# A change to a kernel

A Trainium2 kernel in Tile. Each change is traced through the code before it is run; then its result is given, and at the end why.

## The inputs

From the reference program:

~~~python
D_MODEL = 1024
BATCH = 1
SEQ = 512
DEPTH = 2
N_MIXERS = 2
SB_HEADS = 16
SB_HEAD_DIM = D_MODEL // SB_HEADS
Q_BLOCK = 128
HG_EXPAND = 128
HG_HEADS = D_MODEL // HG_EXPAND
HG_KEY_DIM = HG_EXPAND
HG_VAL_DIM = D_MODEL // HG_HEADS
HG_CHUNK = 64
D_FF = 4 * D_MODEL
N_SB = (DEPTH + N_MIXERS - 1) // N_MIXERS
N_HG = DEPTH // N_MIXERS
EPS = 1e-6
kernel_name = "stick_breaking_hgrn2_hybrid"
_drawn_inputs = setup_inputs
def setup_inputs(seed: int = 0) -> dict:
    key = jax.random.key(seed)
    ks = jax.random.split(key, 12)
    d_in = D_MODEL ** -0.5
    res = (2 * DEPTH) ** -0.5
    nrm = jax.random.normal
    return {
        "x": nrm(ks[0], (BATCH, SEQ, D_MODEL), jnp.float32),
        "norm_gains": 1.0 + 0.02 * nrm(ks[1], (DEPTH, 2, D_MODEL), jnp.float32),
        "sb_w_qkv": nrm(ks[2], (N_SB, D_MODEL, 3 * D_MODEL), jnp.float32) * d_in,
        "sb_q_gain": 1.0 + 0.02 * nrm(ks[3], (N_SB, SB_HEAD_DIM), jnp.float32),
        "sb_k_gain": 1.0 + 0.02 * nrm(ks[4], (N_SB, SB_HEAD_DIM), jnp.float32),
        "sb_w_o": nrm(ks[5], (N_SB, D_MODEL, D_MODEL), jnp.float32) * d_in * res,
        "hg_w_in": nrm(ks[6], (N_HG, D_MODEL, 4 * D_MODEL), jnp.float32) * d_in,
        "hg_lb_logits": 0.5 * nrm(ks[7], (N_HG, D_MODEL), jnp.float32),
        "hg_norm_gain": 1.0 + 0.02 * nrm(ks[8], (N_HG, HG_VAL_DIM), jnp.float32),
        "hg_w_o": nrm(ks[9], (N_HG, D_MODEL, D_MODEL), jnp.float32) * d_in * res,
        "mlp_w1": nrm(ks[10], (DEPTH, D_MODEL, D_FF), jnp.float32) * d_in,
        "mlp_w2": nrm(ks[11], (DEPTH, D_FF, D_MODEL), jnp.float32) * (D_FF ** -0.5) * res,
    }
def setup_inputs(seed=0):
    import zlib
    import numpy as np
    out = dict(_drawn_inputs(seed))
    spreads = {}
    factors = {'norm_gains': 3.02, 'sb_q_gain': 8.0, 'sb_k_gain': 8.0, 'hg_norm_gain': 8.0}
    for name, (base, spread) in spreads.items():
        noise = np.random.default_rng([zlib.crc32(name.encode()), seed]).standard_normal(out[name].shape)
        drawn = base * np.exp(spread * noise) if base else spread * noise
        out[name] = __import__('jax').numpy.asarray(drawn.astype(out[name].dtype))
    for name, factor in factors.items():
        out[name] = (out[name] * factor).astype(out[name].dtype)
    return out
~~~

## The kernel

This version passes the check below. Parts that the changes do not touch are left out, as marked.

~~~python
from contextlib import ExitStack
import concourse.bass as bass
import concourse.tile as tile
from concourse import mybir
from concourse.masks import make_identity
from concourse._compat import with_exitstack
F32 = mybir.dt.float32
F32R = mybir.dt.float32r
I32 = mybir.dt.int32
U8 = mybir.dt.uint8
AF = mybir.ActivationFunctionType
ALU = mybir.AluOpType
AX = mybir.AxisListType
P = 128
D = 1024
S = 512
KT = D // P
TT = S // P
EPS = 1e-6
SLAB = 256
FF = 4 * D
SB_DH = 64
SB_SCALE = 1.0 / SB_DH**0.5
LEVELS = [(2, 1), (8, 1), (32, 0)]
OWN = {2: 20, 8: 4, 32: 0}
def level_columns(H, skip):
    return P // (4 * H), [(4 - back) * H - skip for back in (1, 2, 3)]
COST = {F32: 4.0 / 2400, F32R: 1.0 / 2400}
AHEAD = 150
WARM = 9
LAG = {
    "st": 4.96,
    "bc": 4.0,
    "n": (9.76, 5.0),
    "q": (6.37, 9.0),
    "s0": 2.11,
    "s1": 6.83,
    "s": 2.36,
    "m0": 2.02,
    "u": 1.84,
    "m": 8.82,
    "o": 2.04,
    "head": [
        ("z", 0), 0.46, ("z", 1), 2.26, ("z", 2), 1.2, ("t", 0), ("z", 3), 1.5, ("t", 1), ("a", 0),
        1.54, ("t", 2), ("a", 1), 1.58, ("t", 3), ("a", 2), 1.37, ("a", 3),
    ],
}
@with_exitstack
def trunk(
    ctx: ExitStack,
    tc: tile.TileContext,
    x: bass.AP,
    norm_gains: bass.AP,
    sb_w_qkv: bass.AP,
    sb_q_gain: bass.AP,
    sb_k_gain: bass.AP,
    sb_w_o: bass.AP,
    hg_w_in: bass.AP,
    hg_lb_logits: bass.AP,
    hg_norm_gain: bass.AP,
    hg_w_o: bass.AP,
    mlp_w1: bass.AP,
    mlp_w2: bass.AP,
    level_masks: bass.AP,
    out: bass.AP,
):
    nc = tc.nc
    PSUM = bass.MemoryType.PSUM
    cp = ctx.enter_context(tc.tile_pool(name="cp", bufs=1))
    wp = ctx.enter_context(tc.tile_pool(name="wp", bufs=2))
    ap = ctx.enter_context(tc.tile_pool(name="ap", bufs=2))
    pp = ctx.enter_context(tc.tile_pool(name="pp", bufs=2, space=PSUM))
    BUFS = {
        "P": 16, "Q": 16, "X5": 2, "R4": 4, "B": 2, "qT": 13, "sn": 2, "AT": 3, "sq": 2, "bc": 1,
        "st": 6, "mx": 2, "rx": 2, "ss": 2, "mqk": 2, "tf": 4,
    }
    PB = {"mm": 2, "z": 2, "tr": 3, "av": 1}
    def sb(tag, shape=(P, S), dt=F32, name=None):
        return ap.tile(list(shape), dt, tag=tag, bufs=BUFS[tag], name=name or tag)
    def ps(tag, shape=(P, S), name=None):
        return pp.tile(list(shape), F32, tag=tag, bufs=PB[tag], name=name or f"ps_{tag}")
    def f(t):
        return t.bitcast(F32)
    class Task:
        def __init__(self, gen, ahead=0):
            self.gen, self.ahead = gen, ahead
            self.wake, self.after, self.done = 0.0, [], False
        def ready(self, now):
            return self.wake <= now and all(t.done for t in self.after)
        def step(self, now):
            try:
                with tc.high_priority(offset=self.ahead):
                    got = next(self.gen)
            except StopIteration:
                self.done = True
                return
            self.after = got if isinstance(got, list) else []
            self.wake = now() + (got if isinstance(got, float) else 0.0)
    class Line:
        def __init__(self, width):
            self.at, self.width, self.tasks = 0.0, width, []
        def now(self):
            return self.at
        def spawn(self, gen):
            t = Task(gen, AHEAD)
            self.tasks.append(t)
            return t
        def run(self, gen):
            main = Task(gen)
            while True:
                self.tasks = [t for t in self.tasks if not t.done]
                live = self.tasks[: self.width]
                if main.done and not live:
                    return
                some = [t for t in live if t.ready(self.at)]
                if some:
                    some[0].step(self.now)
                elif not main.done and main.ready(self.at):
                    main.step(self.now)
                else:
                    later = [t.wake for t in live if t.wake > self.at]
                    assert later, "no task can go on"
                    self.at = min(later)
    line = Line(3)
    def mm(o, lhsT, rhs, start, stop, **kw):
        n = rhs.shape[-1]
        nc.tensor.matmul(o, lhsT=lhsT, rhs=rhs, start=start, stop=stop, **kw)
        line.at += COST[rhs.dtype] * max(n, 64)
    def tr(o, in_):
        nc.tensor.transpose(o, in_, ident)
        line.at += 0.108
    def blk(t, n):
        return t[:, n * P : (n + 1) * P]
    ident = cp.tile([P, P], F32, name="ident")
    make_identity(nc, ident)
    ones = cp.tile([P, P], F32, name="ones")
    nc.vector.memset(ones, 1.0)
    ones_r = cp.tile([P, P], F32R, name="ones_r")
    nc.scalar.copy(ones_r, ones)
    rows = sb("AT", (40, P), name="rows")
    nc.sync.dma_start(out=rows[0:32, :], in_=norm_gains.rearrange("l j (k p) -> (l j k) p", p=P))
    nc.sync.dma_start(out=rows[32:40, :], in_=hg_lb_logits.rearrange("a (k p) -> (a k) p", p=P))
    warm = sb("sq", (P, 1), name="warm")
    nc.scalar.activation(out=warm, in_=ones[:, 0:1], func=AF.Sigmoid)
    cols = cp.tile([P, 40], F32, name="cols")
    def gain(layer, j, kt):
        c = (layer * 2 + j) * KT + kt
        return cols[:, c : c + 1]
    masks = cp.tile([P, level_masks.shape[1] - P // 2], U8, name="masks")
    pairs = cp.tile([P, P // 2], F32, name="pairs")
    gqk = cp.tile([P, SB_DH], F32, name="gqk")
    hgain = cp.tile([P, P], F32, name="hgain")
    lb = cp.tile([P, KT], F32, name="lb")
    oml = cp.tile([P, KT], F32, name="oml")
    later = cp.tile([P, S], F32, name="later")
    before = cp.tile([P, 2 * P], F32, name="before")
    nc.vector.memset(later, 0.0)
    nc.gpsimd.affine_select(
        out=later[:, 3 * P :], in_=later[:, 3 * P :], pattern=[[-1, P]], compare_op=ALU.is_gt,
        fill=1.0, base=0, channel_multiplier=1,
    )
    nc.vector.memset(before, 1.0)
    nc.gpsimd.affine_select(
        out=before[:, P:], in_=before[:, P:], pattern=[[1, P]], compare_op=ALU.is_gt,
        fill=0.0, base=0, channel_multiplier=-1,
    )
    def late_constants():
        nc.vector.tensor_mul(gqk, gq, gk)
        masks_i = sb("R4", (P, level_masks.shape[1]), I32, name="masks_i")
        nc.gpsimd.dma_start(out=masks_i, in_=level_masks)
        nc.gpsimd.tensor_copy(pairs, masks_i[:, 0 : P // 2])
        nc.gpsimd.tensor_copy(masks, masks_i[:, P // 2 :])
        lg = cols[:, 32:40]
        e0 = sb("st", (P, 32), name="e0")[:, :KT]
        e1 = sb("st", (P, 32), name="e1")[:, :KT]
        nc.vector.tensor_sub(lb, lg, lg)
        nc.scalar.activation(out=e0, in_=lb, func=AF.Sigmoid)
        nc.scalar.activation(out=e1, in_=lb, func=AF.Sigmoid, scale=-1.0)
        nc.vector.reciprocal(out=e1, in_=e1)
        nc.vector.tensor_mul(e0, e0, e1)
        nc.vector.reciprocal(out=e1, in_=e0)
        nc.vector.tensor_mul(e0, e0, e1)
        nc.vector.tensor_sub(lb, e0, e0)
        nc.vector.tensor_scalar(
            out=oml, in0=lb, scalar1=-1.0, scalar2=1.0, op0=ALU.mult, op1=ALU.add
        )
    def rsqrt(m, n, name):
        y = sb("st", (P, 32), name=f"{name}_y")[:, :n]
        a = sb("st", (P, 32), name=f"{name}_a")[:, :n]
        nc.vector.tensor_scalar(
            out=a.bitcast(I32), in0=m.bitcast(I32), scalar1=1, scalar2=None,
            op0=ALU.logical_shift_right,
        )
        nc.vector.tensor_scalar(
            out=y.bitcast(I32), in0=a.bitcast(I32), scalar1=-1.0, scalar2=float(0x5F3759DF),
            op0=ALU.mult, op1=ALU.add,
        )
        for _ in range(3):
            nc.vector.tensor_mul(a, y, y)
            nc.vector.scalar_tensor_tensor(
                out=a, in0=a, scalar=-0.5, in1=m, op0=ALU.mult, op1=ALU.mult
            )
            nc.vector.scalar_tensor_tensor(
                out=y, in0=a, scalar=1.5, in1=y, op0=ALU.add, op1=ALU.mult
            )
        return y
    def slab_halves(spec):
        w, r0, kt, c0, nc_ = spec
        hi = wp.tile([P, kt, nc_], F32R, tag="wh", bufs=2, name="wh")
        lo = wp.tile([P, kt, nc_], F32R, tag="wl", bufs=2, name="wl")
        h = kt // 2
        def load(a):
            raw = wp.tile([P, h, nc_], F32, tag="wr", bufs=3, name="wr")
            r = r0 + a * h * P
            nc.sync.dma_start(
                out=raw, in_=w[r : r + h * P, c0 : c0 + nc_].rearrange("(k p) c -> p k c", p=P)
            )
            return raw
        def split(a, raw):
            c = slice(a * h, (a + 1) * h)
            nc.scalar.copy(hi[:, c, :], raw)
            nc.vector.tensor_tensor(out=lo[:, c, :], in0=raw, in1=f(hi[:, c, :]), op=ALU.subtract)
        return hi, lo, load, split
    class Weights:
        def __init__(self, plan):
            self.plan, self.ready = list(plan), []
        def prepare(self):
            if self.plan:
                hi, lo, load, split = slab_halves(self.plan.pop(0))
                for a in range(2):
                    split(a, load(a))
                self.ready.append((hi, lo))
        def next(self):
            if not self.ready:
                self.prepare()
            got = self.ready.pop(0)
            self.prepare()
            return got
    def full(w, r0, c0):
        return (w, r0, KT, c0, SLAB)
    def half(w, r0, c0):
        return (w, r0, KT // 2, c0, 2 * SLAB)
    plan = []
    for g in range(4):
        plan += [full(sb_w_qkv[0], 0, n * D + g * SLAB) for n in range(3)]
    def plan_project(w):
        return [half(w, r, c) for r in (0, D // 2) for c in (0, D // 2)]
    def plan_mlp(layer):
        got = []
        for q in range(FF // D):
            got += [full(mlp_w1[layer], 0, q * D + c * SLAB) for c in range(4)]
            got += [full(mlp_w2[layer], q * D, c * SLAB) for c in range(4)]
        return got
    plan += plan_project(sb_w_o[0]) + plan_mlp(0)
    for hp in range(4):
        plan += [full(hg_w_in[0], 0, n * D + hp * SLAB) for n in range(4)]
    plan += plan_project(hg_w_o[0]) + plan_mlp(1)
    weights = Weights(plan)
    def gemm_w(o, wsl, j, acts, toks=slice(0, S)):
        hi, lo = wsl
        c = slice(j * P, (j + 1) * P)
        n = len(acts)
        for k in range(n):
            ah, al = acts[k]
            mm(o, hi[:, k, c], ah[:, toks], k == 0, False)
            mm(o, hi[:, k, c], al[:, toks], False, False)
            mm(o, lo[:, k, c], ah[:, toks], False, k == n - 1)
            yield
    def gemm_x(o, wsl, tt, acts, ks=range(KT)):
        hi, lo = wsl
        c = slice(tt * P, (tt + 1) * P)
        for k in ks:
            ah, al = acts[k]
            mm(o, ah[:, c], hi[:, k, :], k == 0, False)
            mm(o, ah[:, c], lo[:, k, :], False, False)
            mm(o, al[:, c], hi[:, k, :], False, k == KT - 1)
            yield
    def act_pair(tag, name):
        return sb(tag, dt=F32R, name=f"{name}h"), sb(tag, dt=F32R, name=f"{name}l")
    def split_out(p):
        oh, ol = act_pair("Q", "o")
        nc.scalar.copy(oh, p)
        nc.vector.tensor_tensor(out=ol, in0=p, in1=f(oh), op=ALU.subtract)
        return oh, ol
    xT = [cp.tile([P, S], F32, name=f"xT{k}") for k in range(KT)]
    class Norm:
        def __init__(self, layer, j):
            self.layer, self.j = layer, j
            self.acts, self.acc = [], None
        def split(self, k, src=None):
            src = xT[k] if src is None else src
            g = gain(self.layer, self.j, k)
            hi, lo = act_pair("P", "x")
            nc.scalar.activation(out=hi, in_=src, func=AF.Copy, scale=g)
            nc.vector.scalar_tensor_tensor(
                out=lo, in0=src, scalar=g, in1=f(hi), op0=ALU.mult, op1=ALU.subtract
            )
            self.acts.append((hi, lo))
        def add(self, k):
            self.split(k)
            if self.acc is None:
                self.acc = sb("bc", name="acc")
                nc.scalar.activation(out=self.acc, in_=xT[k], func=AF.Square)
            else:
                sq = sb("sq", name="sq")
                nc.scalar.activation(out=sq, in_=xT[k], func=AF.Square)
                nc.vector.tensor_add(self.acc, self.acc, sq)
        def sums(self):
            p = ps("tr", name="ps_st")
            for t in range(TT):
                mm(p[:, t : t + 1], blk(self.acc, t), ones[:, 0:1], True, True)
            return p[:, 0:TT]
        def stats(self, sums):
            m = sb("mx", (P, TT), name="mx")
            nc.vector.tensor_scalar(
                out=m, in0=sums, scalar1=1.0 / D, scalar2=EPS, op0=ALU.mult, op1=ALU.add
            )
            y = rsqrt(m, TT, "rx")
            r = sb("rx", (P, TT), name="rx")
            nc.vector.tensor_copy(r, y)
            return m, r
        def finish(self):
            yield LAG["st"]
            sums = self.sums()
            _, self.r = self.stats(sums)
            yield LAG["bc"]
            self.R = self.spread(self.r)
        def spread(self, r):
# ... lines 329 to 334 left out
                dg = sb("sq", dt=F32R, name="dg")
# ... lines 336 to 338 left out
            R = sb("bc", name="R")
            nc.scalar.copy(R, p)
            return R
    def attention(norm):
        acts = norm.acts
        outs = [None] * KT
        heads = []
        def evac(p, t0, n, which, dst, ss, sq=None):
            d = dst[:, t0 : t0 + n, :]
            sq = sb("sq", name="sqq") if sq is None else sq
# ... lines 349 to 362 left out
        wsl, xin, raws = start["w"], start["x"], start["raws"]
        first = [ps("mm"), ps("mm"), ps("z"), ps("z")]
        with tc.manual_schedule(
            engines={mybir.EngineType.Activation, mybir.EngineType.DVE}
        ):
            for c in range(5):
# ... lines 369 to 387 left out
                if c:
                    for k in (2 * c - 2, 2 * c - 1):
                        for t in range(TT):
                            yield from gemm_x(first[t][:, :SLAB], wsl, t, acts, [k])
        dst = sb("R4", (P, TT, SLAB), name="qk")
        ss0 = sb("ss", (P, 2, 4 * TT), name="ss")
        for t in range(TT):
            if t % 2 == 0:
                sq = sb("sq", name="sqq")
            evac(first[t][:, :SLAB], t, 1, 0, dst, ss0, sq[:, (t % 2) * SLAB : (t % 2 + 1) * SLAB])
        late_constants()
        for c in range(4):
            for t in range(TT):
                junk = sb("sn", (P, SLAB), name="junk")
                nc.scalar.activation(
                    out=junk, in_=xin[c][:, t, :], func=AF.Square, accum_out=ss[:, c, t : t + 1]
                )
        sums = sb("mqk", (P, 32), name="sums")[:, :TT]
        nc.vector.tensor_reduce(
            out=sums, in_=ss.rearrange("p c t -> p t c"), op=ALU.add, axis=AX.X
        )
        mx, r = norm.stats(sums)
        em = sb("mx", (P, TT), name="em")
        nc.vector.tensor_scalar_mul(em, mx, EPS)
        for g in range(4):
            ss = sb("ss", (P, 2, 4 * TT), name="ss") if g else ss0
            qk = [] if g else [dst]
            for which in range(len(qk), 2):
                dst = sb("R4", (P, TT, SLAB), name="qk")
                qk.append(dst)
                wsl = weights.next()
                for hf in range(2):
                    p = ps("mm" if g else "tr")
                    for u in range(2):
                        yield from gemm_x(p[:, u * SLAB : (u + 1) * SLAB], wsl, 2 * hf + u, acts)
                    evac(p, 2 * hf, 2, which, dst, ss)
            m = sb("mqk", (P, 32), name="mqk")
            for which in range(2):
                nc.vector.scalar_tensor_tensor(
                    out=m[:, 16 * which : 16 * which + 16].rearrange("p (t h) -> p t h", h=4),
                    in0=ss[:, which, :].rearrange("p (t h) -> p t h", h=4), scalar=1.0 / SB_DH,
                    in1=em[:, :, None].to_broadcast([P, TT, 4]), op0=ALU.mult, op1=ALU.add,
                )
            rq = rsqrt(m, 32, "rq")
            q, k = qk
            for which in range(2):
                v = qk[which].rearrange("p t (h d) -> p (t h) d", d=SB_DH)
                nc.vector.tensor_tensor(
                    out=v, in0=v,
                    in1=rq[:, 16 * which : 16 * which + 16, None].to_broadcast([P, 16, SB_DH]),
                    op=ALU.mult,
                )
            vs = []
            for pair in range(2):
                shared = {"po": None}
                ready = line.spawn(prepare_pair(q, k, pair, shared))
                for j in range(2):
                    heads.append(line.spawn(head(ready, vs, pair, j, shared, outs, 2 * g + pair)))
            wsl = weights.next()
            V = sb("B", (P, TT, SLAB), name="V")
            for hf in range(2):
                p = ps("mm")
                for u in range(2):
                    yield from gemm_x(p[:, u * SLAB : (u + 1) * SLAB], wsl, 2 * hf + u, acts)
                for u in range(2):
                    t = 2 * hf + u
                    nc.scalar.activation(
                        out=V[:, t, :], in_=p[:, u * SLAB : (u + 1) * SLAB], func=AF.Copy,
                        scale=r[:, t : t + 1],
                    )
            vs.append(V)
        return outs, heads
    live = {"sg": 0}
    def prepare_pair(q, k, pair, shared):
        yield LAG["n"][pair]
        pk = ps("tr", name="pk")
        for t in range(TT):
            tr(blk(pk, t), k[:, t, pair * P : (pair + 1) * P])
        pq = ps("tr", name="pq")
        for t in range(TT):
            tr(blk(pq, t), q[:, t, pair * P : (pair + 1) * P])
        halves = [slice(i * SB_DH, (i + 1) * SB_DH) for i in range(2)]
        kst = [sb("qT", dt=F32R, name="kst") for _ in range(2)]
        qh = [sb("qT", dt=F32R, name="qh") for _ in range(2)]
        ql = [sb("qT", dt=F32R, name="ql") for _ in range(2)]
        for i in range(2):
            own, other = halves[i], halves[1 - i]
            nc.gpsimd.memset(f(ql[i][other, :]), 0.0)
            nc.scalar.copy(kst[i][own, :], pk[own, :])
            nc.scalar.copy(qh[i][own, :], pq[own, :])
            nc.vector.tensor_tensor(
                out=kst[i][other, :], in0=pk[own, :], in1=f(kst[i][own, :]), op=ALU.subtract
            )
            nc.vector.tensor_tensor(
                out=ql[i][own, :], in0=pq[own, :], in1=f(qh[i][own, :]), op=ALU.subtract
            )
            nc.vector.tensor_copy(qh[i][other, :], f(qh[i][own, :]))
        shared.update(k=kst, q=qh, ql=ql, at=line.at)
    def head(ready, vs, pair, j, shared, outs, slot):
        yield [ready]
        yield max(0.01, shared["at"] + LAG["q"][j] - line.at)
        kst, qh, ql = shared["k"][j], shared["q"][j], shared["ql"][j]
        hc = (2 * pair + j) * SB_DH
        while live["sg"] >= BUFS["X5"]:
            yield 0.2
        live["sg"] += 1
        sg_all = sb("X5", (P, 10 * P), name="sg")
        A = [sg_all[:, T * (T + 1) // 2 * P : (T + 1) * (T + 2) // 2 * P] for T in range(TT)]
        def z_of(T):
            W = (T + 1) * P
            N = max(W, 2 * P)
            z = ps("z", name="z")
            mm(z[:, :N], blk(qh, T), kst[:, :N], True, False)
            mm(z[:, :N], blk(ql, T), kst[:, :N], False, True)
            sg = A[T]
            sn = sb("sn", name="sn")
            nc.scalar.activation(out=sn[:, :W], in_=z[:, :W], func=AF.Sigmoid, scale=-SB_SCALE)
            nc.scalar.activation(out=sg, in_=z[:, :W], func=AF.Sigmoid, scale=SB_SCALE)
            rev = sn[:, :W][:, ::-1]
            nc.vector.tensor_tensor_scan(
                out=rev, data0=rev, data1=later[:, S - W :][:, ::-1], initial=1.0,
                op0=ALU.mult, op1=ALU.max,
            )
            nc.vector.tensor_tensor(
                out=sg[:, : W - 1], in0=sg[:, : W - 1], in1=sn[:, 1:W], op=ALU.mult
            )
        at = [None] * TT
        def turn(T):
            W = (T + 1) * P
            p = ps("tr", name="pa")
            for b in range(T + 1):
                tr(blk(p, b), blk(A[T], b))
            at[T] = sb("AT", name="at")
            lead = W - P if T > 1 else 0
            if lead:
                nc.scalar.copy(at[T][:, :lead], p[:, :lead])
            nc.vector.tensor_mul(at[T][:, lead:W], p[:, lead:W], before[:, 2 * P - (W - lead) :])
        def apply(T):
            if shared["po"] is None:
                shared["po"] = ps("av", name="po")
            o = blk(shared["po"], T)[j * SB_DH : (j + 1) * SB_DH, :]
            for b in range(T + 1):
                mm(o, vs[0][:, b, hc : hc + SB_DH], blk(at[T], b), b == 0, b == T)
        for step in LAG["head"]:
            if isinstance(step, float):
                yield step
            else:
                kind, T = step
                while kind == "a" and not vs:
                    yield 0.5
                {"z": z_of, "t": turn, "a": apply}[kind](T)
                if step == ("t", TT - 1):
                    live["sg"] -= 1
        if j == 1:
            outs[slot] = split_out(shared["po"])
    def project(outs, tasks, norm):
        h = KT // 2
        for part in range(2):
            yield tasks[part]
            for c in range(2):
                wsl = weights.next()
                for j in range(4):
                    m = 4 * c + j
                    p = ps("mm")
                    yield from gemm_w(p, wsl, j, outs[part * h : (part + 1) * h])
                    nc.vector.tensor_add(xT[m], xT[m], p)
                    if part:
                        norm.add(m)
    def two(wsl, acts):
        got = [ps("z"), ps("z")]
        for j in range(2):
            yield from gemm_w(got[j], wsl, j, acts)
        return got
    def mlp(norm, after=None):
        last = after is None
        task = line.spawn(norm.finish())
        rounds = FF // D
        for q in range(rounds):
            hid = []
            for c in range(4):
                wsl = weights.next()
                if q + c == 0:
                    early = yield from two(wsl, norm.acts)
                    yield [task]
                for j in range(2):
                    if q + c == 0:
                        p = early[j]
                    else:
                        p = ps("mm")
                        yield from gemm_w(p, wsl, j, norm.acts)
                    u = sb("qT", name="u")
                    nc.vector.scalar_tensor_tensor(
                        out=u, in0=p, scalar=0.0, in1=norm.R, op0=ALU.max, op1=ALU.mult
                    )
                    a = sb("sn", name="a")
                    nc.scalar.activation(out=a, in_=u, func=AF.Square)
                    hh, hl = act_pair("Q", "h")
                    nc.vector.tensor_copy(hh, a)
                    nc.vector.tensor_tensor(out=hl, in0=a, in1=f(hh), op=ALU.subtract)
                    hid.append((hh, hl))
            for c in range(4):
                wsl = weights.next()
                for j in range(2):
                    m = 2 * c + j
                    p = ps("mm")
                    if last and q == rounds - 1 and m == KT - 1:
                        for h in (0, 2):
                            toks = slice(h * P, (h + 2) * P)
                            yield from gemm_w(p[:, toks], wsl, j, hid, toks)
                            nc.vector.tensor_add(xT[m][:, toks], xT[m][:, toks], p[:, toks])
                            line.spawn(store(m, h, 2))
                            p = ps("mm")
# ... lines 600 to 607 left out
    def hgrn(norm):
        task = line.spawn(norm.finish())
        acts = norm.acts
        outs = [None] * KT
        mixes = []
        for hp in range(4):
# ... lines 614 to 623 left out
                    p = ps("mm")
                    yield from gemm_w(p, wsl, j, acts)
                qr = sb("qT", name="qr")
                nc.vector.tensor_mul(qr, p, norm.R)
                s = sb("sn", name="sq_")
# ... lines 629 to 634 left out
                p = ps("mm")
                yield from gemm_w(p, wsl, j, acts)
                fr = sb("qT", name="fr")
# ... lines 638 to 643 left out
                kk = sb("qT", name="kk")
# ... lines 645 to 650 left out
            V = sb("B", (P, TT, SLAB), name="Vh")
            G = sb("R4", (P, TT, SLAB), name="G")
# ... lines 653 to 655 left out
                    p = ps("mm")
# ... lines 657 to 671 left out
    def halves(t, H):
        v = t.rearrange("p (n two h) -> p n two h", two=2, h=H)
        return v[:, :, 0, :], v[:, :, 1, :]
    def take_turns(heads, start):
        yield start
        todo = [(0, scores(heads[0]))]
# ... lines 678 to 681 left out
        turn = 1
# ... lines 683 to 690 left out
    def scores(head):
        q, f_, k = head
        sc = sb("qT", name="sc")
        X = sb("R4", (P, TT, SLAB), name="X")
        even, odd = halves(q, 1)
        e = sb("sn", (P, S // 2), name="e")
        nc.vector.tensor_mul(e[:, :, None], even, halves(k, 1)[0])
        eh, el = [t[:, i * S // 2 : (i + 1) * S // 2] for t in [sb("sn", dt=F32R, name="e2")] for i in range(2)]
        nc.scalar.copy(eh, e)
        nc.vector.tensor_tensor(out=el, in0=e, in1=f(eh), op=ALU.subtract)
        tots, room = {1: f_}, sb("qT", name="tot")
        at, H = 0, 1
# ... lines 703 to 709 left out
        def step_k(H):
            k0, _ = halves(k, H)
            _, t1 = halves(tots[H], 1)
            nc.gpsimd.tensor_tensor(
                out=k0, in0=k0, in1=t1.to_broadcast([P, S // (2 * H), H]), op=ALU.mult
            )
        def step_q(H):
            _, q1 = halves(q, H)
            t0, _ = halves(tots[H], 1)
            nc.vector.tensor_tensor(
                out=q1, in0=q1, in1=t0.to_broadcast([P, S // (2 * H), H]), op=ALU.mult
            )
        def products(at, w):
            got = []
            for i in range(2):
                p = ps("z", name="ps_s")[:, : 2 * w].rearrange("p (b w) -> p b w", w=w)
                for b in range(2):
                    mm(p[:, b, :], blk(k, 2 * i + b), X[:, 2 * i + b, at : at + w], True, True)
                got.append(p)
            return got
        def two_blocks(i):
            return sc[:, 2 * i * P : 2 * (i + 1) * P]
        def keep(o, mask, data):
            g, w = o.shape[2:]
            nc.vector.copy_predicated(
                out=o,
                mask=mask.rearrange("p (g w) -> p g w", g=g)[:, None].to_broadcast([P, 2, g, w]),
                data=data.rearrange("p b (g w) -> p b g w", g=g),
            )
        def fours(H, skip):
            g, (wa, wb, wc) = level_columns(H, skip)
            at = OWN[H] + P // H
            A, B, C = [
# ... lines 743 to 760 left out
        for H in OWN:
# ... lines 762 to 781 left out
        for n, (H, skip) in enumerate(LEVELS):
# ... lines 783 to 791 left out
            for i, p in enumerate(ready):
                o = two_blocks(i).rearrange("p (b n h) -> p b n h", b=2, h=H)[:, :, :, H - 1]
                if n == 0:
                    nc.vector.tensor_tensor(
                        out=o, in0=p[:, :, :own],
                        in1=pairs[:, None, :].to_broadcast([P, 2, own]), op=ALU.mult,
                    )
                else:
                    keep(o[:, :, None, :], masks[:, m0 : m0 + own], p[:, :, :own])
                m = m0 + (own if n else 0)
                at = own
                o = two_blocks(i).rearrange("p (b g w) -> p b g w", b=2, g=g)
                for back, w in enumerate(widths, 1):
                    keep(
                        o[:, :, :, back * H : back * H + w], masks[:, m : m + g * w],
                        p[:, :, at : at + g * w],
                    )
                    m, at = m + g * w, at + g * w
            m0 = m
        tot = tots[P]
        yield
        kt = ps("tr", name="kt")
        for b in range(TT - 1):
            tr(blk(kt, b), blk(k, b))
        kd = sb("sn", name="kd")
        nc.scalar.copy(kd[:, : 3 * P], kt[:, : 3 * P])
        head.append((sc, kd, tot, q))
    def mix(sc, task, V, G, j, outs, slot):
        yield [task]
        yield LAG["m0"]
        s0, kd, tot, q = sc[3]
        c = slice(j * P, (j + 1) * P)
        p = ps("z", name="ps_u")
        for b in range(TT - 1):
            mm(blk(p, b), blk(kd, b), V[:, b, c], True, True)
        state = sb("X5", (P, 3 * P), name="state")
        nc.scalar.copy(blk(state, 0), blk(p, 0))
        for b in range(1, TT - 1):
            nc.vector.scalar_tensor_tensor(
                out=blk(state, b), in0=blk(state, b - 1), scalar=tot[:, b : b + 1], in1=blk(p, b),
                op0=ALU.mult, op1=ALU.add,
            )
        yield LAG["u"]
        po = ps("tr" if j else "av", name="po_h")
        for T in range(TT):
            mm(blk(po, T), blk(s0, T), V[:, T, c], True, T == 0)
            if T:
                mm(blk(po, T), blk(q, T), blk(state, T - 1), False, True)
        sq = sb("sq", name="sqo")
        nc.scalar.activation(out=sq, in_=po, func=AF.Square)
        m = sb("mqk", (P, 32), name="mo")[:, :TT]
        nc.vector.tensor_reduce(
            out=m, in_=sq.rearrange("p (t v) -> p t v", v=P), op=ALU.add, axis=AX.X
        )
        nc.vector.tensor_scalar(
            out=m, in0=m, scalar1=1.0 / P, scalar2=EPS, op0=ALU.mult, op1=ALU.add
        )
        ro = rsqrt(m, TT, "ro")
        og = sb("AT", name="og")
        for T in range(TT):
            nc.vector.scalar_tensor_tensor(
                out=blk(og, T), in0=blk(po, T), scalar=ro[:, T : T + 1], in1=G[:, T, c],
                op0=ALU.mult, op1=ALU.mult,
            )
        yield LAG["m"]
        pt = ps("tr", name="pt")
        for T in range(TT):
            tr(blk(pt, T), blk(og, T))
        outs[slot] = split_out(pt)
    def store(m, t0, n):
        yield LAG["o"]
        p = ps("tr", name="ps_o")
        for t in range(n):
            tr(blk(p, t), blk(xT[m], t0 + t))
        o = sb("AT", name="o")
        nc.scalar.copy(o[:, : n * P], p[:, : n * P])
        nc.sync.dma_start(
            out=out[0, t0 * P : (t0 + n) * P, m * P : (m + 1) * P].rearrange(
                "(t p) c -> p t c", p=P
            ),
            in_=o[:, : n * P].rearrange("p (t c) -> p t c", c=P),
        )
    def trunk_steps():
        outs, heads = yield from attention(Norm(0, 0))
        norm = Norm(0, 1)
        yield from project(outs, [heads[:8], heads[8:]], norm)
        nxt = Norm(1, 0)
        yield from mlp(norm, nxt.add)
        line.width = 3
        outs, mixes = yield from hgrn(nxt)
        norm = Norm(1, 1)
        yield from project(outs, [mixes[:4], mixes[4:]], norm)
        yield from mlp(norm)
    w0, r0, _, c0, _ = weights.plan.pop(0)
    start = {
        "w": [wp.tile([P, KT, SLAB], F32R, tag=t, bufs=2, name=t) for t in ("wh", "wl")],
        "raws": [wp.tile([P, KT // 2, SLAB], F32, tag="wr", bufs=3, name="wr") for _ in range(2)],
        "x": [sb("R4", (P, TT, SLAB), name="xin") for _ in range(4)],
    }
    for c in range(4):
        for j in range(2):
            k = 2 * c + j
            nc.sync.dma_start(
                out=start["x"][c][:, :, j * P : (j + 1) * P],
                in_=x[0, :, k * P : (k + 1) * P].rearrange("(t p) c -> p t c", p=P),
            )
            if j == 0:
                i = 2 * (c % 2)
                nc.sync.dma_start(
                    out=start["raws"][c // 2][:, i : i + 2, :],
                    in_=w0[r0 + 2 * c * P : r0 + 2 * (c + 1) * P, c0 : c0 + SLAB].rearrange(
                        "(k p) c -> p k c", p=P
                    ),
                )
    gq = sb("AT", (P, SB_DH), name="gq")
    gk = sb("AT", (P, SB_DH), name="gk")
    nc.sync.dma_start(out=gq, in_=sb_q_gain.to_broadcast([P, SB_DH]))
    nc.sync.dma_start(out=gk, in_=sb_k_gain.to_broadcast([P, SB_DH]))
    nc.sync.dma_start(out=hgain, in_=hg_norm_gain.to_broadcast([P, P]))
    with tc.manual_schedule(engines={mybir.EngineType.PE}):
        p = ps("av", name="ps_w")
        for _ in range(WARM):
            mm(p[:, 0:P], ones, ones, True, True)
        prow = ps("tr")
        nc.tensor.transpose(prow[:, 0:40], rows, ident[0:40, 0:40])
        nc.vector.tensor_copy(cols, prow[:, 0:40])
        line.run(trunk_steps())
_INS = [
    "x", "norm_gains", "sb_w_qkv", "sb_q_gain", "sb_k_gain", "sb_w_o", "hg_w_in",
    "hg_lb_logits", "hg_norm_gain", "hg_w_o", "mlp_w1", "mlp_w2",
]
_OUTS = [((1, S, D), "float32")]
def _level_masks():
    import numpy as np
    s, t = np.arange(P)[:, None], np.arange(P)[None, :]
    got = []
    for H, skip in LEVELS:
        got.append((s // H == t // H)[:, H - 1 :: H])
        for back in (1, 2, 3):
            near = (s // (4 * H) == t // (4 * H)) & (s // H == t // H - back)
            at = np.arange(P) % (4 * H)
            got.append(near[:, (at >= back * H) & (at < 4 * H - skip)])
    return np.ascontiguousarray(np.concatenate(got, 1).astype(np.int32))
def kernel(**inputs):
    import numpy as _np
    import concourse.bacc as _bacc
    import concourse.tile as _tile
    from concourse import mybir as _mybir
    from concourse.bass_utils import run_bass_kernel_spmd as _run
    nc = _bacc.Bacc("TRN2", target_bir_lowering=False, num_devices=1)
    arrays, args = {}, []
    given = {n: _np.ascontiguousarray(inputs[n]) for n in _INS}
    given["level_masks"] = _level_masks()
    for name, a in given.items():
        arrays[f"in_{name}_dram"] = a
        args.append(nc.dram_tensor(f"in_{name}_dram", a.shape, _mybir.dt.from_np(a.dtype), kind="ExternalInput").ap())
    for i, (shape, dtype) in enumerate(_OUTS):
        dt = _mybir.dt.from_np(_np.dtype(dtype))
        args.append(nc.dram_tensor(f"out_{i}_dram", shape, dt, kind="ExternalOutput").ap())
    with _tile.TileContext(nc) as tc:
# ... lines 952 to 956 left out
~~~

## The check

Each version is built for the chip and then run in the instruction-level simulator with its race detector on. The run must end, and the outputs must be finite and agree with the reference within bounds. A version can fail by a data race, a semaphore race, a deadlock, NaN or inf, wrong values, a read of memory that it has not written, or a refusal by the build. The simulator fills memory that was never written with NaN and refuses most reads of bytes that still belong to an earlier tile. Tile gives a tile its slot at its first write; tiles of one tag take their slots in the order in which the code first writes them, while other ready work may be reordered; a deadlock over slots is found when the kernel is built.

## Change 1, to the kernel above

~~~diff
--- before.py
+++ after.py
@@ -41,8 +41,8 @@
     "m": 8.82,
     "o": 2.04,
     "head": [
-        ("z", 0), 0.46, ("z", 1), 2.26, ("z", 2), 1.2, ("t", 0), ("z", 3), 1.5, ("t", 1), ("a", 0),
-        1.54, ("t", 2), ("a", 1), 1.58, ("t", 3), ("a", 2), 1.37, ("a", 3),
+        ("z", 0), 0.46, ("z", 1), 2.26, ("z", 2), 1.2, ("t", 0), ("z", 3), 1.5, ("t", 1),
+        1.6, ("t", 2), ("a", 0), 1.8, ("t", 3), 2.2, ("a", 1),
     ],
 }
 @with_exitstack
@@ -68,15 +68,17 @@
     PSUM = bass.MemoryType.PSUM
     cp = ctx.enter_context(tc.tile_pool(name="cp", bufs=1))
     wp = ctx.enter_context(tc.tile_pool(name="wp", bufs=2))
+    gp = ctx.enter_context(tc.tile_pool(name="gp", bufs=16))
     ap = ctx.enter_context(tc.tile_pool(name="ap", bufs=2))
     pp = ctx.enter_context(tc.tile_pool(name="pp", bufs=2, space=PSUM))
     BUFS = {
-        "P": 16, "Q": 16, "X5": 2, "R4": 4, "B": 2, "qT": 13, "sn": 2, "AT": 3, "sq": 2, "bc": 1,
+        "P": 16, "Q": 16, "X5": 2, "R4": 4, "B": 2, "qT": 13, "sn": 2, "sq": 2, "bc": 1, "H5": 2,
         "st": 6, "mx": 2, "rx": 2, "ss": 2, "mqk": 2, "tf": 4,
     }
     PB = {"mm": 2, "z": 2, "tr": 3, "av": 1}
     def sb(tag, shape=(P, S), dt=F32, name=None):
-        return ap.tile(list(shape), dt, tag=tag, bufs=BUFS[tag], name=name or tag)
+        pool = gp if tag in "PQ" else ap
+        return pool.tile(list(shape), dt, tag=tag, bufs=BUFS[tag], name=name or tag)
     def ps(tag, shape=(P, S), name=None):
         return pp.tile(list(shape), F32, tag=tag, bufs=PB[tag], name=name or f"ps_{tag}")
     def f(t):
@@ -137,7 +139,7 @@
     nc.vector.memset(ones, 1.0)
     ones_r = cp.tile([P, P], F32R, name="ones_r")
     nc.scalar.copy(ones_r, ones)
-    rows = sb("AT", (40, P), name="rows")
+    rows = sb("H5", (40, P), name="rows")
     nc.sync.dma_start(out=rows[0:32, :], in_=norm_gains.rearrange("l j (k p) -> (l j k) p", p=P))
     nc.sync.dma_start(out=rows[32:40, :], in_=hg_lb_logits.rearrange("a (k p) -> (a k) p", p=P))
     warm = sb("sq", (P, 1), name="warm")
@@ -153,19 +155,13 @@
     lb = cp.tile([P, KT], F32, name="lb")
     oml = cp.tile([P, KT], F32, name="oml")
     later = cp.tile([P, S], F32, name="later")
-    before = cp.tile([P, 2 * P], F32, name="before")
     nc.vector.memset(later, 0.0)
     nc.gpsimd.affine_select(
         out=later[:, 3 * P :], in_=later[:, 3 * P :], pattern=[[-1, P]], compare_op=ALU.is_gt,
         fill=1.0, base=0, channel_multiplier=1,
     )
-    nc.vector.memset(before, 1.0)
-    nc.gpsimd.affine_select(
-        out=before[:, P:], in_=before[:, P:], pattern=[[1, P]], compare_op=ALU.is_gt,
-        fill=0.0, base=0, channel_multiplier=-1,
-    )
     def late_constants():
-        nc.vector.tensor_mul(gqk, gq, gk)
+        nc.vector.tensor_mul(gqk, gq[:, 0, :], gq[:, 1, :])
         masks_i = sb("R4", (P, level_masks.shape[1]), I32, name="masks_i")
         nc.gpsimd.dma_start(out=masks_i, in_=level_masks)
         nc.gpsimd.tensor_copy(pairs, masks_i[:, 0 : P // 2])
@@ -210,7 +206,7 @@
         lo = wp.tile([P, kt, nc_], F32R, tag="wl", bufs=2, name="wl")
         h = kt // 2
         def load(a):
-            raw = wp.tile([P, h, nc_], F32, tag="wr", bufs=3, name="wr")
+            raw = wp.tile([P, h, nc_], F32, tag="wr", bufs=2, name="wr")
             r = r0 + a * h * P
             nc.sync.dma_start(
                 out=raw, in_=w[r : r + h * P, c0 : c0 + nc_].rearrange("(k p) c -> p k c", p=P)
@@ -437,24 +433,30 @@
                     in1=rq[:, 16 * which : 16 * which + 16, None].to_broadcast([P, 16, SB_DH]),
                     op=ALU.mult,
                 )
-            vs = []
+            vs, older = [], heads[-4:]
             for pair in range(2):
-                shared = {"po": None}
+                shared = {}
                 ready = line.spawn(prepare_pair(q, k, pair, shared))
                 for j in range(2):
                     heads.append(line.spawn(head(ready, vs, pair, j, shared, outs, 2 * g + pair)))
             wsl = weights.next()
-            V = sb("B", (P, TT, SLAB), name="V")
+            yield older
+            V = []
             for hf in range(2):
                 p = ps("mm")
                 for u in range(2):
                     yield from gemm_x(p[:, u * SLAB : (u + 1) * SLAB], wsl, 2 * hf + u, acts)
+                v = sb("B", (P, 2, 4, 2, SB_DH), dt=F32R, name="V")
                 for u in range(2):
                     t = 2 * hf + u
-                    nc.scalar.activation(
-                        out=V[:, t, :], in_=p[:, u * SLAB : (u + 1) * SLAB], func=AF.Copy,
-                        scale=r[:, t : t + 1],
+                    src = p[:, u * SLAB : (u + 1) * SLAB].rearrange("p (h d) -> p h d", d=SB_DH)
+                    vh, vl = v[:, u, :, 0, :], v[:, u, :, 1, :]
+                    nc.scalar.activation(out=vh, in_=src, func=AF.Copy, scale=r[:, t : t + 1])
+                    nc.vector.scalar_tensor_tensor(
+                        out=vl, in0=src, scalar=r[:, t : t + 1], in1=f(vh), op0=ALU.mult,
+                        op1=ALU.subtract,
                     )
+                V.append(v)
             vs.append(V)
         return outs, heads
     live = {"sg": 0}
@@ -487,7 +489,7 @@
         yield [ready]
         yield max(0.01, shared["at"] + LAG["q"][j] - line.at)
         kst, qh, ql = shared["k"][j], shared["q"][j], shared["ql"][j]
-        hc = (2 * pair + j) * SB_DH
+        own, other = [slice(i * SB_DH, (i + 1) * SB_DH) for i in (j, 1 - j)]
         while live["sg"] >= BUFS["X5"]:
             yield 0.2
         live["sg"] += 1
@@ -508,26 +510,48 @@
                 out=rev, data0=rev, data1=later[:, S - W :][:, ::-1], initial=1.0,
                 op0=ALU.mult, op1=ALU.max,
             )
+            nc.gpsimd.affine_select(
+                out=sg[:, W - P :], in_=sg[:, W - P :], pattern=[[-1, P]], compare_op=ALU.is_gt,
+                fill=0.0, base=0, channel_multiplier=1,
+            )
             nc.vector.tensor_tensor(
                 out=sg[:, : W - 1], in0=sg[:, : W - 1], in1=sn[:, 1:W], op=ALU.mult
             )
-        at = [None] * TT
+        at = []
+        def of(t, T):
+            v = t[:, : 8 * P] if T > 1 else t[:, 6 * P :]
+            v = v.rearrange("p (b two q) -> p b two q", two=2, q=P)
+            return v[:, : T + 1, (T + 1) % 2, :] if T else v[:, 1:, 0, :]
         def turn(T):
             W = (T + 1) * P
             p = ps("tr", name="pa")
             for b in range(T + 1):
                 tr(blk(p, b), blk(A[T], b))
-            at[T] = sb("AT", name="at")
-            lead = W - P if T > 1 else 0
-            if lead:
-                nc.scalar.copy(at[T][:, :lead], p[:, :lead])
-            nc.vector.tensor_mul(at[T][:, lead:W], p[:, lead:W], before[:, 2 * P - (W - lead) :])
-        def apply(T):
-            if shared["po"] is None:
+            if not at:
+                at.extend(sb("H5", (P, 10 * P), dt=F32R, name=n) for n in ("ath", "atl"))
+            ah, al = [of(t, T) for t in at]
+            src = p[:, :W].rearrange("p (b q) -> p b q", q=P)
+            nc.scalar.copy(ah, src)
+            nc.vector.tensor_tensor(out=al, in0=src, in1=f(ah), op=ALU.subtract)
+        def apply(half):
+            if not half:
                 shared["po"] = ps("av", name="po")
-            o = blk(shared["po"], T)[j * SB_DH : (j + 1) * SB_DH, :]
-            for b in range(T + 1):
-                mm(o, vs[0][:, b, hc : hc + SB_DH], blk(at[T], b), b == 0, b == T)
+            n, first, to = ((4, 0, 0) if half else (2, 7 * P, 2 * P))
+            for b in range(n):
+                w = P if b == n - 1 else 2 * P
+                for i, t in enumerate(at):
+                    mm(
+                        shared["po"][:, to : to + w], vs[0][b // 2][:, b % 2, 2 * pair + j],
+                        t[:, first + 2 * b * P : first + 2 * b * P + w], b + i == 0, b == n - 1 and i == 1,
+                    )
+        def gather():
+            if j == 0:
+                shared["sum"] = sb("qT", name="sum")
+            po, to = [
+                t.rearrange("p (t q) -> p t q", q=P) for t in (shared["po"], shared["sum"])
+            ]
+            nc.scalar.copy(to[own], po[other][:, ::-1, :])
+            nc.vector.tensor_tensor(out=to[own], in0=po[own][:, ::-1, :], in1=to[own], op=ALU.add)
         for step in LAG["head"]:
             if isinstance(step, float):
                 yield step
@@ -538,8 +562,9 @@
                 {"z": z_of, "t": turn, "a": apply}[kind](T)
                 if step == ("t", TT - 1):
                     live["sg"] -= 1
+        gather()
         if j == 1:
-            outs[slot] = split_out(shared["po"])
+            outs[slot] = split_out(shared["sum"])
     def project(outs, tasks, norm):
         h = KT // 2
         for part in range(2):
@@ -847,7 +872,7 @@
             out=m, in0=m, scalar1=1.0 / P, scalar2=EPS, op0=ALU.mult, op1=ALU.add
         )
         ro = rsqrt(m, TT, "ro")
-        og = sb("AT", name="og")
+        og = sb("H5", name="og")
         for T in range(TT):
             nc.vector.scalar_tensor_tensor(
                 out=blk(og, T), in0=blk(po, T), scalar=ro[:, T : T + 1], in1=G[:, T, c],
@@ -863,7 +888,7 @@
         p = ps("tr", name="ps_o")
         for t in range(n):
             tr(blk(p, t), blk(xT[m], t0 + t))
-        o = sb("AT", name="o")
+        o = sb("H5", name="o")
         nc.scalar.copy(o[:, : n * P], p[:, : n * P])
         nc.sync.dma_start(
             out=out[0, t0 * P : (t0 + n) * P, m * P : (m + 1) * P].rearrange(
@@ -885,7 +910,7 @@
     w0, r0, _, c0, _ = weights.plan.pop(0)
     start = {
         "w": [wp.tile([P, KT, SLAB], F32R, tag=t, bufs=2, name=t) for t in ("wh", "wl")],
-        "raws": [wp.tile([P, KT // 2, SLAB], F32, tag="wr", bufs=3, name="wr") for _ in range(2)],
+        "raws": [wp.tile([P, KT // 2, SLAB], F32, tag="wr", bufs=2, name="wr") for _ in range(2)],
         "x": [sb("R4", (P, TT, SLAB), name="xin") for _ in range(4)],
     }
     for c in range(4):
@@ -903,10 +928,9 @@
                         "(k p) c -> p k c", p=P
                     ),
                 )
-    gq = sb("AT", (P, SB_DH), name="gq")
-    gk = sb("AT", (P, SB_DH), name="gk")
-    nc.sync.dma_start(out=gq, in_=sb_q_gain.to_broadcast([P, SB_DH]))
-    nc.sync.dma_start(out=gk, in_=sb_k_gain.to_broadcast([P, SB_DH]))
+    gq = sb("H5", (P, 2, SB_DH), name="gq")
+    nc.sync.dma_start(out=gq[:, 0, :], in_=sb_q_gain.to_broadcast([P, SB_DH]))
+    nc.sync.dma_start(out=gq[:, 1, :], in_=sb_k_gain.to_broadcast([P, SB_DH]))
     nc.sync.dma_start(out=hgain, in_=hg_norm_gain.to_broadcast([P, P]))
     with tc.manual_schedule(engines={mybir.EngineType.PE}):
         p = ps("av", name="ps_w")
~~~

### Trace

1. Hunks, in order.
- `LAG["head"]`: new order z0, z1, z2, t0, z3, t1, t2, a0, t3, a1, with waits of 1.6, 1.8 and 2.2 at the end.
- Pools: `gp` takes tags P and Q. Tag AT (3 slots) goes; tag H5 (2 slots) comes.
- `rows`, `og`, `o` and `gq` move to H5; `gk` becomes `gq[:, 1, :]`.
- `before` is removed; `wr` goes from 3 slots to 2, in `load` and in `start`.
- V: two F32R tiles `[P, 2, 4, 2, 64]` of tag B, holding high and low parts, after `yield older`.
- `z_of`: an `affine_select` on gpsimd zeroes the upper part of the diagonal block.
- `turn`/`of`: two H5 tiles `ath` and `atl` of 10 blocks each.
- `apply(half)`: a fresh `av` tile at half 0, with 128-row outputs.
- `gather`: adds the two halves into a qT tile `sum`.

2. Space. H5 is 2 × 10·128·4 = 10240 bytes per partition. Against it stand AT at 3 × 2048 = 6144, `before` at 1024 and one `wr` slot of 4·256·4 = 4096. The net change is −1024 bytes. A B slot stays at 1024 elements of 4 bytes. Closed.

3. Early H5 users. `rows` is written by two DMAs and read by the PE transpose into `prow`. `gq` is written by two DMAs, and `late_constants` reads `gq[:, 0, :]` and `gq[:, 1, :]`. Two tiles, two slots, both finished with before any head. `start["raws"]` takes both `wr` slots, and later loads follow their splits. Nothing remains open there.

4. V. Is a slot reused while older heads read it? `older = heads[-4:]` is taken before the four new heads are appended, so at g = 0 it is empty and at g = 1 it is the four heads of g = 0. `yield older` holds the main generator until they are done, so the writes come after all earlier reads in code order. `vs[0][b // 2][:, b % 2, 2 * pair + j]` is a [128, 2, 64] operand: 128 columns, high part first. The operands of the split are one PSUM and one SBUF tensor on the vector engine, which is legal.

5. `z_of` mask. The select on `sg[:, W-P:]` keeps column < row. The following multiply covers `W - 1` columns; the last column is zero in every row after the select. The gpsimd operand is SBUF. This replaces `before`.

6. `of` and `apply`, by block index in the 10-block tile. T=3: `(3+1)%2 = 0` gives 0, 2, 4, 6. T=2: 1 gives 1, 3, 5. T=1: base 6, `(1+1)%2 = 0` gives 6 and 8. T=0: base 6, pair 1, gives 8. Written: 0 to 6 and 8. `apply(0)` has `first = 7 * P`, n = 2: b=0 reads blocks 7 and 8, b=1 reads block 9. Who writes 7 and 9? No line does. T=1 also overwrites T=0 in block 8, and T=3 overwrites T=1 in block 6. `gather` reverses po, so po block 2 must be T=1 and block 3 must be T=0, which calls for T=1 in 7 and 9. This is a certain fault at simulation: moving bytes that no instruction of this tile wrote.

7. The next question is whether the build gets that far. H5 has two slots and one head takes both. Does a second head write `ath` before the first head finishes reading? `LAG["q"]` is (6.37, 9.0), both measured from `shared["at"]`, so head 1 starts 2.63 after head 0. The gate `live["sg"] >= BUFS["X5"]` admits two heads at once. `Line(3)` serves the first three live tasks; after the first `prepare_pair` ends these are head 0, head 1 and the second `prepare_pair`. The heads therefore run interleaved.

8. Timeline on `line.at`, from each head's start, waits only. t0: 0.46 + 2.26 + 1.2 = 3.92. t1: 5.42. t2 and a0: 7.02. t3: 8.82. a1: 11.02. For head 1 add 2.63: t0 6.55, t1 8.05, t2 and a0 9.65. Head 0's a1 stands at 11.02, so head 1's t0, t1, t2 and a0 all come before it.

9. Could costs of steps reverse that? From head 0's a0 to its a1 lie 1.8 + 2.2 in waits and t3's 4 × 0.108 = 0.43 in work, about 4.4. Head 1's a0 trails head 0's a0 by 2.63 plus slips. A main step of `gemm_x` at 256 F32R columns is 3 × 0.107 = 0.32, so each wake slips by at most a few tenths, for both heads alike. A net 1.8 of extra slip would be needed on head 1 alone. The `not vs` poll of 0.5 would only bring the two a0 steps closer. The order in step 8 holds.

10. Slots under that order. Head 0's `ath` and `atl` hold both H5 slots from its t0 until their last reader, the matmuls of a1. Head 1's t0 calls `nc.scalar.copy(ah, src)` into its own `ath`, whose first write needs an H5 slot, so it waits for head 0's a1. Head 1's a0 is `mm(... t[:, first + ...])` on those same tiles, so it waits for head 1's copies. The PE runs under `tc.manual_schedule(engines={mybir.EngineType.PE})`, so its order is the code order: head 1's a0 before head 0's a1. The cycle is: head 0 a1 after head 1 a0 (PE order), head 1 a0 after head 1's `ath` write (data), that write after head 0 a1 (slot). The Trainium skill describes the PE as starting and completing matmuls in program order, so no later matmul slips past.

11. A second squeeze lies on the same path. That does not open the cycle.

12. Did the old code have this cycle? AT had one tile per turn, each released by its own `apply(T)`, and three slots; `po` was shared by both heads. The new `ath`/`atl` live from t0 to a1, which makes head 0's lifetime long enough to span head 1's t0 and a0.

13. `shared["po"]`. Head 1's a0 also replaces `shared["po"]` before head 0's a1, so head 0's second half and its `gather` would land in head 1's tile. This is a further wrong-value fault, later than the cycle.

14. `gather` and `sum`. `sum` is one qT tile per pair; two pairs hold 12 of 13 slots and `sum` is the 13th. With pair 0 finished, pair 1 (6), its `sum` (1) and the next pair (6) make 13. The copy from `po[other]` to `to[own]` shifts 64 partitions, as the `kst` copy does. The vector add has one PSUM input. Within one bank the two accumulation groups run one after the other, so the second start flag harms no open group.

15. Partly unseen are `attention`, `hgrn` and others; the cycle uses printed lines only. Ranking: the slot cycle of step 10 is met when the schedule is built, before any simulation. The unwritten blocks of step 6 would be met next, in the simulator, as NaN or a refused read. The `po` mix-up follows. The forecast is a deadlock over the two H5 slots, with the unwritten read as the alternative if the heads' order differed.

Verdict before the run: it deadlocks (chance of passing: 3 in 100).

### Result

The version deadlocked.

~~~text
DeadlockException: Deadlock detected!
Tile ath_959 (needed by I-961, InstTensorCopy from kernel.py::534) is waiting for a slot of tag 'H5' of pool 'ap' (bufs=2); all of that tag's slots are held by ath_896, atl_897.
Tile wh_1256 (needed by I-1260, InstTensorCopy from kernel.py::217) is waiting for a slot of tag 'wh' (without tag= or offset=, a tile's tag is its name) of pool 'wp' (bufs=2); all of that tag's slots are held by wh_713, wh_929.
Tile wr_1503 (needed by I-1504, InstDMACopy from kernel.py::211) is waiting for a slot of tag 'wr' (without tag= or offset=, a tile's tag is its name) of pool 'wp' (bufs=2); all of that tag's slots are held by wr_1258, wr_1262.
If the tiles on a line above must be live at the same time, raise bufs= for their tag or give some of them another tag.
  line 975, in kernel: with _tile.TileContext(nc) as tc:
~~~

## Trying a fix

Step 10 found it: `ath_959` is the next head's copy, and `ath_896` and `atl_897` fill H5; the `wh` and `wr` lines are likely followers. A repair must admit one head from t0 through `gather`, which also cures step 13; space forbids four slots. Step 6's block choice is mended too.

~~~diff
--- before.py
+++ after.py
@@ -460,5 +460,5 @@
             vs.append(V)
         return outs, heads
-    live = {"sg": 0}
+    live = {"sg": 0, "at": 0}
     def prepare_pair(q, k, pair, shared):
         yield LAG["n"][pair]
@@ -522,5 +522,5 @@
             v = t[:, : 8 * P] if T > 1 else t[:, 6 * P :]
             v = v.rearrange("p (b two q) -> p b two q", two=2, q=P)
-            return v[:, : T + 1, (T + 1) % 2, :] if T else v[:, 1:, 0, :]
+            return v[:, : T + 1, int(T < 3), :] if T else v[:, 1:, 0, :]
         def turn(T):
             W = (T + 1) * P
@@ -558,4 +558,8 @@
             else:
                 kind, T = step
+                if step == ("t", 0):
+                    while live["at"]:
+                        yield 0.2
+                    live["at"] = 1
                 while kind == "a" and not vs:
                     yield 0.5
@@ -564,4 +568,5 @@
                     live["sg"] -= 1
         gather()
+        live["at"] = 0
         if j == 1:
             outs[slot] = split_out(shared["sum"])
~~~

The next head emits t0 only after the previous a1 and `gather`, so two H5 slots and one `av` slot suffice in code order. T=1 now fills blocks 7 and 9, T=0 block 8, T=2 blocks 1, 3, 5, T=3 blocks 0, 2, 4, 6. Tile sizes stay. Spawn order should keep the gate first come, first served. Risks are `og` with two slots instead of three, and left-out lines; a pass is likely. Chance of passing: 73 in 100.

The patched version passed the check.

The pass confirms that the gate cures the deadlock: one head at a time holds both H5 slots, in code order (not run on a chip). It gives up overlap of two heads' turns and applies; z steps may still overlap. The block mend was not run alone. "space forbids four slots" is unproven: left-out lines hide the total, and step 2 gives a net change only. The try's claim that a repair must admit one head from t0 is too strict for the cycle of step 10: issuing the next head's a0 after the previous head's a1 would also break it, provided that the `tr` slots of step 11 then suffice, which was not run.

## Why change 1 failed

The deciding rule, from the code's fixed PE order and Tile's slots: the reader that frees a slot must not stand, in a fixed order, behind work that needs that slot. Before the change each `at[T]` took one of AT's three slots and had its own `apply(T)` as last reader, so no tile of AT was held across several turns of another head.

On a chip. The build stops while the instructions are being ordered, so no program exists and nothing reaches a chip.

The trace in hindsight. The forecast was right. Step 10 decided it, and the waits in steps 8 and 9 recount correctly. The message settles step 7's doubt. Step 9's bound of a few tenths on a slip counts main steps alone: a wake can also wait for another task's step, and the eight transposes of one `prepare_pair` come to 0.86.

Step 14 is false in "as the `kst` copy does": that copy goes from `pk[own, :]` to `kst[i][own, :]` without a shift; the shifted write is the subtract into `kst[i][other, :]`.

Step 6's unwritten blocks 7 and 9 recount correctly but were never met in a run. The patched version lacks that fault: `int(T < 3)` puts T=1 in 7 and 9 and leaves T=0 in 8. Step 13's `shared["po"]` mix-up, also not run, is absent there: the next head's a0 follows its t0, which waits on `live["at"]` until a1 and `gather()` of the head before, with no yield between those two.

To carry over. When a change lengthens a tile's life across several steps of interleaved tasks while one engine's order is fixed, place both tasks' steps on one timeline. Where all of the tag's slots are held, check that the last reader that frees one is not ordered behind work, on that engine, that depends on the next task's first write to that tag.
